# A change to a kernel

A Trainium2 kernel in Tile for eight cores. Each change is traced through the code before it is run; then its result is given, and at the end why.

## The inputs

From the reference program:

~~~python
D_MODEL = 2048
BATCH = 1
SEQ = 512
DEPTH = 1
MIX_WIDTH = D_MODEL
CONV_CH = MIX_WIDTH // 2
CONV_GROUPS = 8
CONV_K = 31
GDN_HEAD_DIM = 128
GDN_V_HEADS = (MIX_WIDTH // 2) // GDN_HEAD_DIM
GDN_QK_HEADS = GDN_V_HEADS // 2
GDN_K_WIDTH = GDN_QK_HEADS * GDN_HEAD_DIM
GDN_V_WIDTH = GDN_V_HEADS * GDN_HEAD_DIM
SHORT_CONV_K = 4
CHUNK = 64
D_FF = ((8 * D_MODEL // 3 + 255) // 256) * 256
FFN_CONV_K = 3
EPS = 1e-6
IN_WIDTH = 2 * CONV_CH + 2 * GDN_K_WIDTH + 2 * GDN_V_WIDTH + 2 * GDN_V_HEADS
kernel_name = "hymba_style_conformer_conv_gated_deltanet_convffn"
_drawn_inputs = setup_float32
def setup_float32(seed: int = 0) -> dict:
    key = jax.random.key(0)
    ks = jax.random.split(key, 24)
    L = DEPTH
    def nrm(k, shape, scale):
        return jax.random.normal(k, shape, jnp.float32) * scale
    dt = jnp.exp(jax.random.uniform(ks[10], (L, GDN_V_HEADS), jnp.float32,
                                    np.log(1e-3).astype(np.float32), np.log(1e-1).astype(np.float32)))
    return {
        "x": nrm(ks[0], (BATCH, SEQ, D_MODEL), 1.0),
        "mix_norm_g": 1.0 + nrm(ks[1], (L, D_MODEL), 0.02),
        "w_in": nrm(ks[2], (L, D_MODEL, IN_WIDTH), D_MODEL ** -0.5),
        "conv_dw_w": nrm(ks[3], (L, CONV_K, CONV_CH), CONV_K ** -0.5),
        "conv_dw_b": nrm(ks[4], (L, CONV_CH), 0.02),
        "conv_ln_g": 1.0 + nrm(ks[5], (L, CONV_CH), 0.02),
        "conv_ln_b": nrm(ks[6], (L, CONV_CH), 0.02),
        "conv_pw_w": nrm(ks[7], (L, CONV_CH, CONV_CH), CONV_CH ** -0.5),
        "conv_pw_b": nrm(ks[8], (L, CONV_CH), 0.02),
        "gdn_conv_w": nrm(ks[9], (L, SHORT_CONV_K, 2 * GDN_K_WIDTH + GDN_V_WIDTH), SHORT_CONV_K ** -0.5),
        "gdn_a_log": jnp.log(jax.random.uniform(ks[11], (L, GDN_V_HEADS), jnp.float32, 1.0, 16.0)),
        "gdn_dt_bias": dt + jnp.log(-jnp.expm1(-dt)),
        "gdn_norm_g": 1.0 + nrm(ks[12], (L, GDN_HEAD_DIM), 0.02),
        "w_out": nrm(ks[13], (L, MIX_WIDTH, D_MODEL), MIX_WIDTH ** -0.5),
        "ffn_norm_g": 1.0 + nrm(ks[14], (L, D_MODEL), 0.02),
        "w_up": nrm(ks[15], (L, D_MODEL, 2 * D_FF), D_MODEL ** -0.5),
        "ffn_conv_w": nrm(ks[16], (L, FFN_CONV_K, D_FF), FFN_CONV_K ** -0.5),
        "ffn_conv_b": nrm(ks[17], (L, D_FF), 0.02),
        "w_down": nrm(ks[18], (L, D_FF, D_MODEL), D_FF ** -0.5),
        "final_norm_g": 1.0 + nrm(ks[19], (D_MODEL,), 0.02),
    }
def setup_float32(seed=0):
    import zlib
    import numpy as np
    out = dict(_drawn_inputs(seed))
    spreads = {}
    factors = {'mix_norm_g': 3.407,
     'conv_dw_b': 19.443,
     'conv_ln_g': 44.416,
     'conv_ln_b': 52.816,
     'conv_pw_b': 35.264,
     'gdn_norm_g': 7.378,
     'ffn_norm_g': 11.71,
     'ffn_conv_b': 16.857,
     'final_norm_g': 8.491}
    for name, (base, spread) in spreads.items():
        noise = np.random.default_rng([zlib.crc32(name.encode()), seed]).standard_normal(out[name].shape)
        drawn = base * np.exp(spread * noise) if base else spread * noise
        out[name] = __import__('jax').numpy.asarray(drawn.astype(out[name].dtype))
    for name, factor in factors.items():
        out[name] = (out[name] * factor).astype(out[name].dtype)
    return out
def setup_inputs():
    return {k: jnp.asarray(v).astype(jnp.bfloat16) for k, v in setup_float32(0).items()}
~~~

## The kernel

This version passes the check below. Parts that the changes do not touch are left out, as marked.

~~~python
from concourse import mybir
import concourse.bass as bass
BF = mybir.dt.bfloat16
F32 = mybir.dt.float32
I32 = mybir.dt.int32
ALU = mybir.AluOpType
ACTF = mybir.ActivationFunctionType
GRP = [list(range(8))]
EPS = 1e-6
AX8 = ("core_a", "core_b", "hbm")
def input_shard_spec():
    return {
        "ffn_norm_g": (None, AX8),
        "conv_dw_w": (None, None, AX8),
        "conv_dw_b": (None, AX8),
        "conv_ln_g": (None, AX8),
        "conv_ln_b": (None, AX8),
        "conv_pw_w": (None, None, AX8),
        "conv_pw_b": (None, AX8),
        "w_out": (None, None, AX8),
        "ffn_conv_w": (None, None, AX8),
        "ffn_conv_b": (None, AX8),
        "w_down": (None, AX8, None),
    }
def kernel(tc, ins, outs):
    nc = tc.nc
    out = outs[0]
    PE, DVE, ACT, POOL, SP = nc.tensor, nc.vector, nc.scalar, nc.gpsimd, nc.sync
    with tc.sbuf_pool(name="keep", bufs=1) as kp, tc.psum_pool(name="ps", bufs=1) as pp:
        mix_cm = tc.sbuf_pool(name="mix", bufs=1)
        mp = mix_cm.__enter__()
        def T(shape, dt=BF, name=None, pool=None, tag=None, bufs=None):
            kw = {}
            if tag is not None:
                kw["tag"] = tag
            if bufs is not None:
                kw["bufs"] = bufs
            return (pool or mp).tile(shape, dt, name=name, **kw)
        def PS(shape, dt=F32, name=None, tag="ps", bufs=4):
            return pp.tile(shape, dt, name=name, tag=tag, bufs=bufs)
        def sync_dep(inst, on, why):
            tc.add_manual_dep(inst.ins, on.ins.name, mybir.DependencyInfo(mybir.DependencyClass.Sync, mybir.DependencyReason.DATA),
                              reason=why)
# ... lines 44 to 59 left out
        def xs(t, c):
            return x2[c // 2][:, t, c % 2, :]
        def ld_w(dst, off, rows=slice(0, 2048)):
            return SP.dma_start(out=dst, in_=win[rows, off].rearrange("(k p) c -> p k c", p=128))
        def rsqrt(dst, src, scale):
            n = dst.shape[0]
            ACT.activation(dst, src, ACTF.Ln, scale=scale, bias=epst[0:n])
            ACT.activation(dst, dst, ACTF.Exp, scale=-0.5)
        xg = T([128, 16, 512], name="xg")
        ss = T([128, 4, 4], F32, name="ss")
        with tc.manual_schedule():
# ... lines 71 to 129 left out
            tmpm = T([128, 4, 128], name="tmpm", tag="A1")
            def lm(ls):
                for l in ls:
                    DVE.tensor_scalar(tmpm[:, l % 4, :], yl[:], float(1 << l), -1.0, ALU.is_ge, ALU.mult)
                for l in ls:
                    DVE.scalar_tensor_tensor(lmask[:, l, :], yl[:], float(2 << l), tmpm[:, l % 4, :], ALU.is_lt, ALU.mult)
# ... lines 136 to 148 left out
            def row_rstd():
                DVE.tensor_reduce(sst[:], ss[:], mybir.AxisListType.X, ALU.add)
                rsqrt(rst[:], sst[:], 1.0 / 2048)
                for c in range(4):
                    DVE.tensor_scalar(dgt[:, c, :], identf[:], rst[:, c:c + 1], None, ALU.mult)
            def row_bcast():
                for c in range(4):
                    PE.matmul(psr[:, c * 128:(c + 1) * 128], onesf[:], dgt[:, c, :], start=True, stop=True)
# ... lines 157 to 159 left out
            for c in range(4):
# ... lines 161 to 184 left out
                if c == 1:
# ... lines 186 to 189 left out
                    for i in range(4):
                        DVE.tensor_scalar(dgs[:, i, :], identb[:], prmA[:, i:i + 1], None, ALU.mult)
                if c == 2:
                    pstc = PS([128, 31], BF, name="pstc")
                    PE.transpose(pstc[:], prmc[:], identb[0:31, 0:31])
                    prmC = T([128, 31], F32, name="prmC")
                    ACT.copy(prmC[:], pstc[:])
            row_bcast()
            for i in range(4, 8):
                DVE.tensor_scalar(dgs[:, i, :], identb[:], prmA[:, i:i + 1], None, ALU.mult)
            dgw = T([128, 31, 128], name="dgw", tag="x0")
            for i in range(31):
                POOL.tensor_scalar(dgw[:, i, :], cmat[:], prmC[:, i:i + 1], None, ALU.mult)
        wvz = T([128, 16, 2, 128], name="wvz", tag="w2")
        ld_w(wvz[:, :, 0, :], bass.ds(pid * 128 + 3072, 128))
        ld_w(wvz[:, :, 1, :], bass.ds(pid * 128 + 4096, 128))
        wpw = T([128, 8, 128], name="wpw")
        SP.dma_start(out=wpw[:], in_=ins["conv_pw_w"][0].rearrange("(k p) c -> p k c", p=128))
        xr = T([128, 4, 256], name="xr")
        SP.dma_start(out=xr[:], in_=ins["x"][0, :, bass.ds(pid * 256, 256)].rearrange("(t p) c -> p t c", p=128))
        wo = T([128, 16, 256], name="wo", tag="w1")
        chain = [SP.dma_start(out=wo[:, 8 * i:8 * i + 8], in_=ins["w_out"][0, 1024 * i:1024 * i + 1024, :].rearrange(
            "(k p) c -> p k c", p=128)) for i in range(2)]
        POOL.memset(prm3[:], 0.0)
        SP.dma_start(out=prm3[0:2, :], in_=ins["ffn_norm_g"][0].rearrange("(r c) -> r c", c=128))
        for w in range(3):
            SP.dma_start(out=prm3[2 + 5 * w:7 + 5 * w, :],
                         in_=ins["ffn_conv_w"][0, w, 0:640].rearrange("(r c) -> r c", c=128))
        SP.dma_start(out=prm3[17:22, :], in_=ins["ffn_conv_b"][0, 0:640].rearrange("(r c) -> r c", c=128))
        SP.dma_start(out=prm3[22:25, 0:64], in_=ins["ffn_conv_w"][0, :, 640:704])
        SP.dma_start(out=prm3[25:26, 0:64], in_=ins["ffn_conv_b"][:, 640:704])
        g8 = T([8, 256], name="g8")
        SP.dma_start(out=g8[:], in_=ins["final_norm_g"][:].rearrange("(q f) -> q f", q=8))
        wup = T([128, 16, 2, 704], name="wup", pool=kp)
        wupt = T([128, 16, 2, 64], name="wupt", pool=kp)
        for k in range(0, 16, 2):
            rows = slice(k * 128, (k + 2) * 128)
            for s in range(2):
                d = SP.dma_start(out=wup[:, k:k + 2, s, :],
                                 in_=ins["w_up"][0, rows, bass.ds(pid * 704 + 5632 * s, 704)].rearrange(
                                     "(k p) c -> p k c", p=128))
                sync_dep(d, chain[-2], "few loads in flight, so that exchanges do not queue behind them")
                chain.append(d)
        ENG = {mybir.EngineType.PE, mybir.EngineType.Activation, mybir.EngineType.DVE}
        man = tc.manual_schedule(engines=ENG)
        man.__enter__()
        def clampy(src, nm, n=512):
            y = T([128, n], name=f"y{nm}", tag="YC", bufs=2)
            DVE.tensor_scalar(y[:], src, -43.0, None, ALU.max)
            return y
        def sig1(y, nm, n=512):
            e = T([128, n], F32, name=f"e{nm}", tag="f32", bufs=5)
            ACT.activation(e[:], y[:], ACTF.Exp, scale=-1.0)
            return e
        def sig2(e):
            ACT.activation(e[:], e[:], ACTF.Ln, bias=1.0)
        def sig3(e, nm, n=512):
            g = T([128, n], name=f"g{nm}", tag="SG", bufs=2)
            ACT.activation(g[:], e[:], ACTF.Exp, scale=-1.0)
            return g
        def sigm(y, nm, n=512):
            e = sig1(y, nm, n)
            sig2(e)
            return sig3(e, nm, n)
        def scaled(psrc, nm):
            buf = T([128, 515], name=f"cb{nm}")
            DVE.memset(buf[:, 0:3], 0.0)
            DVE.tensor_tensor(buf[:, 3:515], psrc[:], rsb[:], ALU.mult)
            return buf
        def short_conv(buf, d0, nm, t0=0, n=512):
            pc = PS([128, n], name=f"pc{nm}")
            for j in range(4):
                PE.matmul(pc[:], dgs[:, d0 + j, :], buf[:, t0 + j:t0 + j + n], start=(j == 0), stop=(j == 3))
            return pc
        class Proj:
            def __init__(self, w, s, nm):
                self.w, self.s, self.nm, self.p = w, s, nm, None
            def go(self, k0, k1):
                if self.p is None:
                    self.p = PS([128, 512], name=f"pj{self.nm}", tag="acc", bufs=3)
                for k in range(k0, k1):
                    PE.matmul(self.p[:], self.w[:, k, self.s, :], xg[:, k, :], start=(k == 0), stop=(k == 15))
        pg, pa = Proj(wag, 1, "g"), Proj(wag, 0, "a")
        pv, pz = Proj(wvz, 0, "v"), Proj(wvz, 1, "z")
# ... lines 274 to 308 left out
        lnb = T([128, 4], F32, name="lnb")
# ... lines 310 to 314 left out
        pgr = PS([128, 4, 128], name="pgr", tag="acc", bufs=3)
# ... lines 316 to 318 left out
        gc = T([128, 4], F32, name="gc")
# ... lines 320 to 323 left out
        dif = T([128, 4, 128], F32, name="dif", tag="f32", bufs=5)
        for h in range(2):
# ... lines 326 to 333 left out
            pnk.append(t_)
            pg.go(10 + 3 * h, 13 + 3 * h)
            if h == 0:
                DVE.tensor_tensor(dif[:], pgr[:], gc[:].unsqueeze(2).to_broadcast([128, 4, 128]), ALU.subtract)
        lnb4 = lnb[:].unsqueeze(2).to_broadcast([128, 4, 128])
        dmx = T([128, 4, 128], F32, name="dmx", tag="f32", bufs=5)
        DVE.scalar_tensor_tensor(dmx[:], dif[:], 0.0, lnb4, ALU.max, ALU.subtract)
        for h in range(2):
            t_ = T([128, 256], F32, name=f"rk{h}", tag="f32", bufs=5)
            ACT.activation(t_[:], pnk[h][:], ACTF.Ln, bias=epst[:])
            rk.append(t_)
        for h in range(2):
            ACT.activation(rk[h][:], rk[h][:], ACTF.Exp, scale=-0.5)
        for h in range(2):
            DVE.scalar_tensor_tensor(kn[:, 2 * h:2 * h + 2, :].rearrange("p c f -> p (c f)"), sk[h][:], 1.0, rk[h][:], ALU.mult, ALU.mult)
        dB = T([128, 4, 128], name="dB")
        ACT.activation(dB[:], dmx[:], ACTF.Exp, scale=-1.0)
        pa.go(0, 2)
        pkk = PS([128, 4, 128], name="pkk")
        lb = T([128, 4, 128], name="lb")
        nl = T([128, 7, 4, 128], name="nl", tag="x1")
        idb2 = identb[:].unsqueeze(1).to_broadcast([128, 2, 128])
        ptt = PS([128, 4, 128], BF, name="ptt")
        tn = [T([128, 2, 128], name=f"tn0{h}", tag=f"tn{h}", bufs=2) for h in range(2)]
        tt = [T([128, 2, 128], name=f"tt0{h}", tag=f"tt{h}", bufs=2) for h in range(2)]
        def level_mask(l, h):
            cs = slice(2 * h, 2 * h + 2)
            DVE.tensor_tensor(nl[:, l, cs], lb[:, cs], lmask[:, l, :].unsqueeze(1).to_broadcast([128, 2, 128]), ALU.mult)
        for h in range(2):
            cs = slice(2 * h, 2 * h + 2)
            for c in (2 * h, 2 * h + 1):
                PE.matmul(pkk[:, c, :], kn[:, c, :], kn[:, c, :], start=True, stop=True)
            pa.go(2 + 2 * h, 4 + 2 * h)
            DVE.tensor_tensor(lb[:, cs], pkk[:, cs], dB[:, cs], ALU.mult)
            level_mask(0, h)
            DVE.tensor_tensor(tn[h][:], nl[:, 0, cs], idb2, ALU.add)
        for h in range(2):
            cs = slice(2 * h, 2 * h + 2)
            for c in range(2):
                PE.transpose(ptt[:, 2 * h + c, :], tn[h][:, c, :], identb[:])
            pa.go(6 + 2 * h, 8 + 2 * h)
            ACT.copy(tt[h][:], ptt[:, cs])
            level_mask(1, h)
        lm((4, 5, 6))
        for i in range(8, 12):
            DVE.tensor_scalar(dgs[:, i, :], identb[:], prmA[:, i:i + 1], None, ALU.mult)
        ag = T([128, 512], name="ag", tag="A2")
        DVE.tensor_tensor(ag[:], pg.p[:], rsb[:], ALU.mult)
        eag = sig1(clampy(ag[:], "a"), "a")
        fac = T([128, 4, 4], F32, name="fac")
        DVE.tensor_copy(fac[:, 0, :], lnb[:])
        DVE.tensor_tensor(fac[:, 1, :], lnb[:], gc[:], ALU.add)
        DVE.tensor_copy(fac[:, 3, :], pgr[:, :, 127])
        DVE.tensor_tensor(fac[:, 2, :], fac[:, 3, :], gc[:], ALU.subtract)
        fill = []
        def later(fn, cost=0.0):
            fill.append((cost, fn))
        def F(us):
            while fill and us > 0:
                cost, fn = fill.pop(0)
                fn()
                us -= cost
            while fill and fill[0][0] == 0.0:
                fill.pop(0)[1]()
        def mm(pj, k0, k1):
            for k in range(k0, k1):
                later(lambda k=k: pj.go(k, k + 1), 0.263)
        V = {}
        def conv_in():
            sig2(eag)
            th = sig3(eag, "a")
            av = T([128, 512], name="av", tag="A1")
            DVE.tensor_tensor(av[:], pa.p[:], rsb[:], ALU.mult)
            ub = T([128, 542], name="ub")
            DVE.memset(ub[:, 0:30], 0.0)
            DVE.tensor_tensor(ub[:, 30:542], th[:], av[:], ALU.mult)
            V["ub"] = ub
        def gate_factors():
            ef = T([128, 4, 4], F32, name="ef")
            ACT.activation(ef[:], fac[:], ACTF.Exp)
            eg = T([128, 4, 128], name="eg")
            ACT.activation(eg[:], pgr[:], ACTF.Exp)
            dmn = T([128, 4, 128], F32, name="dmn", tag="f32", bufs=5)
            DVE.tensor_scalar(dmn[:], dif[:], 0.0, None, ALU.min)
            dT = T([128, 4, 128], name="dT")
            ACT.activation(dT[:], dmn[:], ACTF.Exp)
            DVE.tensor_tensor(dT[:], dT[:], minc[:].unsqueeze(1).to_broadcast([128, 4, 128]), ALU.mult)
            V.update(ef=ef, eg=eg, dT=dT)
        prm = T([128, 5], F32, name="prm")
        cb = T([128, 1], F32, name="cb")
        def col(i):
            return prm[:, i:i + 1]
        def conv_par():
            pstb = PS([128, 5], BF, name="pstb")
            PE.transpose(pstb[:], prmb[:], identb[0:5, 0:5])
            DVE.tensor_copy(prm[:], pstb[:])
            dwb = T([128, 1], name="dwb")
            DVE.tensor_copy(dwb[:], pstb[:, 0:1])
            V["dwb"] = dwb
        def conv_par2():
            dwb = V["dwb"]
            pcb = PS([128, 1], name="pcb")
            PE.matmul(pcb[:], cmat[:], dwb[:], start=True, stop=True)
            DVE.tensor_copy(cb[:], pcb[:])
        pus = {}
        def conv_mm(h, j):
            if j == 0:
                pus[h] = PS([128, 256], name=f"pu{h}", tag="acc", bufs=3)
            PE.matmul(pus[h][:], dgw[:, j, :], V["ub"][:, j + 256 * h:j + 256 * h + 256], start=(j == 0), stop=(j == 30))
        def gather(dst, src, stream, pat="R p f -> S p R f"):
            with tc.collective(replica_groups=GRP, shared_outs=[dst], sems=1, stream=stream) as cc:
                inc = cc.remote_dma_broadcast_einops(dst, src, remote_sem=cc.sems[0], repeat=pat)
                cc.wait_inc(cc.sems[0], inc, acquire=[dst])
        uall = T([128, 8, 512], name="uall", tag="w0")
        aall = T([128, 8, 512], name="aall", tag="x0")
        oall = T([128, 8, 512], name="oall", tag="x1")
        def tail(h):
            W = {}
            def s1():
                W["sq"] = T([128, 256], name=f"sqc{h}", tag="SQ", bufs=2)
                ACT.activation(W["sq"][:], pus[h][:], ACTF.Square, bias=cb[:])
            def s2():
                pvr = PS([128, 256], name=f"pvr{h}")
                PE.matmul(pvr[:], onesm[:], W["sq"][:], start=True, stop=True)
                W["rl"] = T([128, 256], F32, name=f"rl{h}", tag="f32", bufs=5)
                rsqrt(W["rl"][:], pvr[:], 1.0)
            def s3():
                un = T([128, 256], F32, name=f"un{h}", tag="f32", bufs=5)
                DVE.scalar_tensor_tensor(un[:], pus[h][:], cb[:], W["rl"][:], ALU.add, ALU.mult)
                DVE.tensor_scalar(un[:], un[:], col(1), col(2), ALU.mult, ALU.add)
                W["un"] = un
                W["y"] = clampy(un[:], f"u{h}", 256)
            def s4():
                W["g"] = sigm(W["y"], f"u{h}", 256)
            def s5():
                um = T([128, 256], name=f"umine{h}")
                DVE.tensor_tensor(um[:], W["un"][:], W["g"][:], ALU.mult)
                gather(uall[:, :, h * 256:(h + 1) * 256], um[:], f"u{h}")
            return s1, s2, s3, s4, s5
        def pointwise(h):
            tk = slice(h * 256, (h + 1) * 256)
            pp_ = PS([128, 256], name=f"pp{h}", tag="acc", bufs=3)
            for k in range(8):
                PE.matmul(pp_[:], wpw[:, k, :], uall[:, k, tk], start=(k == 0), stop=(k == 7))
            am = T([128, 256], name=f"amine{h}")
            ACT.activation(am[:], pp_[:], ACTF.Identity, bias=col(3))
            gather(aall[:, :, tk], am[:], f"a{h}")
        def kt():
            pkt = PS([128, 4, 128], BF, name="pkt")
            for c in range(4):
                PE.transpose(pkt[:, c, :], kn[:, c, :], identb[:])
            kT = T([128, 4, 128], name="kT", tag="YC", bufs=2)
            ACT.copy(kT[:], pkt[:])
            V["kbg"] = T([128, 4, 128], name="kbg")
            V["kd"] = T([128, 4, 128], name="kd")
            for c in range(4):
                DVE.tensor_scalar(V["kbg"][:, c, :], kT[:, c, :], V["ef"][:, 1, c:c + 1], None, ALU.mult)
            for c in range(4):
                DVE.tensor_scalar(V["kd"][:, c, :], kT[:, c, :], V["ef"][:, 2, c:c + 1], None, ALU.mult)
        def v1():
            V["vb0"] = scaled(pv.p, "v")
        def v2():
            V["pcv"] = short_conv(V["vb0"], 8, "v")
            V["yv"] = clampy(V["pcv"][:], "v")
        def v3():
            g = sigm(V["yv"], "v")
            V["vs"] = T([128, 512], name="sv")
            DVE.tensor_tensor(V["vs"][:], V["pcv"][:], g[:], ALU.mult)
        def v4():
            pvt = PS([128, 4, 128], BF, name="pvt")
            for c in range(4):
                PE.transpose(pvt[:, c, :], V["vs"][:, c * 128:(c + 1) * 128], identb[:])
            V["vb"] = T([128, 4, 128], name="vb")
            for c in range(4):
                DVE.tensor_scalar(V["vb"][:, c, :], pvt[:, c, :], V["ef"][:, 0, c:c + 1], None, ALU.mult)
        def q2():
            V["pcq"] = short_conv(qb, 4, "q")
            V["yq"] = clampy(V["pcq"][:], "q")
        def q3():
            g = sigm(V["yq"], "q")
            V["qs"] = T([128, 512], name="sq")
            DVE.tensor_tensor(V["qs"][:], V["pcq"][:], g[:], ALU.mult)
            V["sqq"] = T([128, 512], name="sqq", tag="SQ", bufs=2)
            DVE.tensor_tensor(V["sqq"][:], V["qs"][:], V["qs"][:], ALU.mult)
        def q4():
            pn = PS([128, 512], name="pnq")
            PE.matmul(pn[:], onesb[:, 0:128], V["sqq"][:], start=True, stop=True)
            r = T([128, 512], F32, name="rq", tag="f32", bufs=5)
            rsqrt(r[:], pn[:], 1.0)
            V["qn"] = T([128, 4, 128], name="qn")
            DVE.scalar_tensor_tensor(V["qn"][:].rearrange("p c f -> p (c f)"), V["qs"][:], 128.0 ** -0.5, r[:], ALU.mult, ALU.mult)
        def q5():
            pqk = PS([128, 4, 128], name="pqk")
            for c in range(4):
                PE.matmul(pqk[:, c, :], kn[:, c, :], V["qn"][:, c, :], start=True, stop=True)
            V["qk"] = T([128, 4, 128], name="qk")
            DVE.tensor_tensor(V["qk"][:], pqk[:], V["dT"][:], ALU.mult)
            V["qg"] = T([128, 4, 128], name="qg")
            DVE.tensor_tensor(V["qg"][:], V["qn"][:], V["eg"][:], ALU.mult)
        zs = T([128, 512], name="zs")
        def z1():
            V["zz"] = T([128, 512], name="zz", tag="A2")
            DVE.tensor_tensor(V["zz"][:], pz.p[:], rsb[:], ALU.mult)
            V["yz"] = clampy(V["zz"][:], "z")
        def z2():
            DVE.tensor_tensor(zs[:], V["zz"][:], sigm(V["yz"], "z")[:], ALU.mult)
        t0, t1 = tail(0), tail(1)
        def cm(h, j0, j1):
            for j in range(j0, j1):
                later(lambda j=j: conv_mm(h, j), 0.131)
        prf = T([128, 26], F32, name="prf", pool=kp)
        gfin = T([128, 256], name="gfin", pool=kp)
        bsum = T([128, 128], F32, name="bsum", pool=kp)
        def ffn_par():
            pst3 = PS([128, 26], BF, name="pst3")
            PE.transpose(pst3[:], prm3[:], identb[0:26, 0:26])
            DVE.tensor_copy(prf[:], pst3[:])
            selq = T([128, 128], name="selq")
            xm = T([128, 128], I32, name="xm")
            DVE.tensor_scalar(xm[:], ii[:], 7, None, ALU.bitwise_and)
            DVE.tensor_tensor(selq[:], xm[:], jj[:], ALU.is_equal)
            pgf = PS([128, 256], name="pgf")
            PE.matmul(pgf[:], selq[0:8, :], g8[:], start=True, stop=True)
            ACT.copy(gfin[:], pgf[:])
            DVE.tensor_scalar(bsum[:], xo[:], 8.0, None, ALU.is_lt)
        x1g, ssr, xres, p1s, xbs = [], [], [], [], []
        def wo_a(h, m, k0, k1):
            if m == 0 and k0 == 0:
                p1s.append(PS([128, 2, 256], name=f"p1{h}", tag="acc", bufs=3))
            p1, tk = p1s[h], slice(h * 256, (h + 1) * 256)
            if k0 == 0:
                for t in range(2):
                    PE.matmul(p1[:, m, t * 128:(t + 1) * 128], xr[:, 2 * h + t, m * 128:(m + 1) * 128], identb[:],
                              start=(m == 0 and t == 0), stop=False, skip_group_check=True)
            for k in range(k0, k1):
                PE.matmul(p1[:, m, :], wo[:, k, m * 128:(m + 1) * 128], aall[:, k, tk], start=False, stop=False,
                          skip_group_check=True)
        def wo_o(h):
            p1, tk = p1s[h], slice(h * 256, (h + 1) * 256)
            for m in range(2):
                for k in range(8):
                    PE.matmul(p1[:, m, :], wo[:, 8 + k, m * 128:(m + 1) * 128], oall[:, k, tk], start=False,
                              stop=(k == 7), skip_group_check=True)
            xb = T([128, 2, 256], name=f"xb{h}", pool=kp)
            xgm = T([128, 2, 256], name=f"xgm{h}", pool=kp)
            sqx = T([128, 2, 256], name=f"sqx{h}", tag="SQ", bufs=2)
            for m in range(2):
                DVE.tensor_copy(xb[:, m, :], p1[:, m, :])
            for m in range(2):
                DVE.tensor_scalar(xgm[:, m, :], xb[:, m, :], prf[:, m:m + 1], None, ALU.mult)
            ACT.activation(sqx[:], xb[:], ACTF.Square)
            xbs.append(xb)
            pss = PS([1, 256], name=f"pss{h}")
            ssm = T([1, 256], F32, name=f"ssm{h}", pool=kp)
            xgh = T([128, 8, 512], name=f"xgh{h}", pool=kp)
            ssh = T([8, 256], F32, name=f"ssh{h}", pool=kp)
            x1g.append(xgh)
            ssr.append(ssh)
            def rest():
                for m in range(2):
                    PE.matmul(pss[:], onesb[:, 0:1], sqx[:, m, :], start=(m == 0), stop=(m == 1))
                DVE.tensor_copy(ssm[:], pss[:])
                with tc.collective(replica_groups=GRP, shared_outs=[xgh[:], ssh[:]], sems=1, stream=f"x{h}") as cc:
                    inc = cc.remote_dma_broadcast_einops(xgh[:], xgm[:].rearrange("p m t -> p (m t)"), remote_sem=cc.sems[0],
                                                         repeat="R p f -> S p R f")
                    inc += cc.remote_dma_broadcast_einops(ssh[:], ssm[:], remote_sem=cc.sems[0], repeat="R p t -> S (R p) t")
                    cc.wait_inc(cc.sems[0], inc, acquire=[xgh[:], ssh[:]])
            return rest
        later(q2, 1.05)
        mm(pa, 10, 16)
        later(conv_in)
        mm(pv, 0, 2)
        later(q3)
        mm(pv, 2, 4)
        later(conv_par, 0.1)
        later(gate_factors)
        mm(pv, 4, 8)
        later(conv_par2, 0.05)
        cm(0, 0, 15)
        later(q4, 0.27)
        cm(0, 15, 31)
        later(t0[0])
        cm(1, 0, 6)
        later(t0[1], 0.13)
        cm(1, 6, 14)
        later(t0[2])
        later(kt, 0.27)
        cm(1, 14, 20)
        later(t0[3])
        cm(1, 20, 31)
        later(t0[4])
        later(t1[0])
        mm(pv, 8, 10)
        later(t1[1], 0.13)
        mm(pv, 10, 14)
        later(t1[2])
        mm(pv, 14, 16)
        later(t1[3])
        later(v1)
        later(q5, 0.27)
        mm(pz, 0, 4)
        later(t1[4])
        later(v2, 1.05)
        mm(pz, 4, 10)
        later(v3)
        mm(pz, 10, 16)
        later(z1)
        later(lambda: pointwise(0), 1.05)
        later(v4, 0.27)
        later(ffn_par, 0.3)
        for l in range(1, 7):
            m2, tn2, tt2 = [], [], []
            for h in range(2):
                pm = PS([128, 2, 128], name=f"pm{l}{h}")
                for c in range(2):
                    PE.matmul(pm[:, c, :], nl[:, l, 2 * h + c, :], tt[h][:, c, :], start=True, stop=True)
                m = T([128, 2, 128], name=f"m2{l}{h}", tag=f"m2{h}", bufs=2)
                (DVE.tensor_copy if h == 0 else ACT.copy)(m[:], pm[:])
                m2.append(m)
            if l < 6:
# ... lines 654 to 656 left out
            for h in range(2):
                p = PS([128, 2, 128], name=f"pt{l}{h}")
                for c in range(2):
                    PE.matmul(p[:, c, :], tn[h][:, c, :], m2[h][:, c, :], start=True, stop=False)
                    PE.matmul(p[:, c, :], identb[:], tt[h][:, c, :], start=False, stop=True)
                t_ = T([128, 2, 128], name=f"tt{l}{h}", tag=f"tt{h}", bufs=2)
                ACT.copy(t_[:], p[:])
                tt2.append(t_)
                if l < 6:
# ... lines 666 to 668 left out
                    t_ = T([128, 2, 128], name=f"tn{l}{h}", tag=f"tn{h}", bufs=2)
                    DVE.tensor_tensor(t_[:], p[:], tn[h][:], ALU.add)
                    tn2.append(t_)
            F(0.6)
            tt = tt2
            tn = tn2
        def tts(c):
            return tt[c // 2][:, c % 2, :]
        F(1000.0)
        ef, kbg, kd, vb, qk, qg = (V[n] for n in ("ef", "kbg", "kd", "vb", "qk", "qg"))
        pu2 = PS([128, 4, 128], name="pu2")
        for c in range(4):
            PE.matmul(pu2[:, c, :], tts(c), vb[:, c, :], start=True, stop=True)
        uu = T([128, 4, 128], name="uu")
        ACT.copy(uu[:], pu2[:])
        pw_ = PS([128, 4, 128], name="pw_")
        for c in range(4):
            PE.matmul(pw_[:, c, :], tts(c), kbg[:, c, :], start=True, stop=True)
        wt = T([128, 4, 128], name="wt")
        DVE.tensor_copy(wt[:], pw_[:])
        pwT = PS([128, 4, 128], name="pwT")
        for c in range(4):
            PE.matmul(pwT[:, c, :], kbg[:, c, :], tts(c), start=True, stop=True)
        pointwise(1)
        nwT = T([128, 4, 128], name="nwT")
        ACT.activation(nwT[:], pwT[:], ACTF.Copy, scale=-1.0)
        pA = PS([128, 3, 128], name="pA")
        for c in range(1, 3):
            PE.matmul(pA[:, c, :], wt[:, c, :], kd[:, c, :], start=True, stop=True)
        aT = T([128, 3, 128], name="aT")
        for c in range(1, 3):
            DVE.scalar_tensor_tensor(aT[:, c, :], identf[:], ef[:, 3, c:c + 1], pA[:, c, :], ALU.mult, ALU.subtract)
        st = T([128, 4, 128], name="st")
        pvn = [PS([128, 2, 128], name=f"pvn{h}") for h in range(2)]
        po = [PS([128, 2, 128], name=f"po{h}") for h in range(2)]
        vn = [T([128, 2, 128], name=f"vn{h}") for h in range(2)]
        def vnew(c):
            PE.matmul(pvn[c // 2][:, c % 2, :], tts(c), vb[:, c, :], start=True, stop=(c == 0))
            if c > 0:
                PE.matmul(pvn[c // 2][:, c % 2, :], nwT[:, c, :], st[:, c, :], start=False, stop=True)
        def outp(c):
            PE.matmul(po[c // 2][:, c % 2, :], vn[c // 2][:, c % 2, :], qk[:, c, :], start=True, stop=(c == 0))
            if c > 0:
                PE.matmul(po[c // 2][:, c % 2, :], st[:, c, :], qg[:, c, :], start=False, stop=True)
        O = [{}, {}]
        def norm1(h):
            osq = T([128, 256], name=f"osq{h}", tag="SQ", bufs=2)
            ACT.activation(osq[:], po[h][:].rearrange("p c f -> p (c f)"), ACTF.Square)
            pos = PS([128, 256], name=f"pos{h}")
            PE.matmul(pos[:], onesm[:], osq[:], start=True, stop=True)
            ro = T([128, 256], F32, name=f"ro{h}", tag="f32", bufs=5)
            rsqrt(ro[:], pos[:], 1.0)
            O[h]["ro"] = ro
        def norm2(h):
            tk = slice(h * 256, (h + 1) * 256)
            rz = T([128, 256], F32, name=f"rz{h}", tag="f32", bufs=5)
            DVE.scalar_tensor_tensor(rz[:], O[h]["ro"][:], col(4), zs[:, tk], ALU.mult, ALU.mult)
            om = T([128, 256], name=f"omine{h}")
            DVE.tensor_tensor(om[:], po[h][:].rearrange("p c f -> p (c f)"), rz[:], ALU.mult)
            gather(oall[:, :, tk], om[:], f"o{h}")
        for c in range(3):
            pS = PS([128, 128], name=f"pS{c}")
            PE.matmul(pS[:], kd[:, c, :], uu[:, c, :], start=True, stop=(c == 0))
            if c > 0:
                PE.matmul(pS[:], aT[:, c, :], st[:, c, :], start=False, stop=True)
            DVE.tensor_copy(st[:, c + 1, :], pS[:])
            if c == 0:
                vnew(0)
                wo_a(0, 0, 0, 4)
            if c == 1:
                vnew(1)
                ACT.copy(vn[0][:], pvn[0][:])
                wo_a(0, 0, 4, 8)
        outp(0)
        outp(1)
        vnew(2)
        vnew(3)
        ACT.copy(vn[1][:], pvn[1][:])
        wo_a(0, 1, 0, 6)
        norm1(0)
        outp(2)
        outp(3)
        z2()
        norm2(0)
        norm1(1)
        wo_a(0, 1, 6, 8)
        norm2(1)
        wo_a(1, 0, 0, 8)
        rest0 = wo_o(0)
        wo_a(1, 1, 0, 8)
        rest0()
        wo_o(1)()
        man.__exit__(None, None, None)
        mix_cm.__exit__(None, None, None)
        late_cm = tc.sbuf_pool(name="late", bufs=1, reuse_waits="tile")
# ... lines 764 to 769 left out
        def rstd2(h):
            pr2 = PS([128, 256], name=f"pr2{h}")
            PE.matmul(pr2[:], onesf[0:8, :], ssr[h][:], start=True, stop=True)
            r2 = T([128, 256], F32, name=f"r2{h}", pool=lp)
            rsqrt(r2[:], pr2[:], 1.0 / 2048)
            rs2.append(r2)
        def up(h, m):
            M = 128 if m < 5 else 64
            gu = gus[m]
            o = h * 256
            def xk(k):
                return x1g[h][:, k // 2, (k % 2) * 256:(k % 2 + 1) * 256]
            if m < 5:
                pgu = PS([128, 2, 256], name=f"pgu{h}{m}", tag="acc", bufs=3)
                for s in range(2):
                    for k in range(16):
                        PE.matmul(pgu[:, s, :], wup[:, k, s, m * 128:m * 128 + 128], xk(k),
                                  start=(k == 0), stop=(k == 15), skip_group_check=True)
                if m == 0:
                    rstd2(h)
                DVE.tensor_tensor(gu[:, :, 2 + o:258 + o], pgu[:], rs2[h][:].unsqueeze(1).to_broadcast([128, 2, 256]), ALU.mult)
            else:
                pgu = PS([128, 256], name=f"pgu{h}{m}", tag="acc", bufs=3)
                for k in range(16):
                    PE.matmul(pgu[:], wupt[:, k].rearrange("p s f -> p (s f)"), xk(k), start=(k == 0), stop=(k == 15))
                for s in range(2):
                    ps_ = slice(64 * s, 64 * s + 64)
                    DVE.tensor_tensor(gu[0:64, s, 2 + o:258 + o], pgu[ps_, :], rs2[h][ps_, :], ALU.mult)
            if m < 5:
                ws = [prf[0:M, 2 + 5 * w + m:3 + 5 * w + m] for w in range(3)]
                bb = prf[0:M, 17 + m:18 + m]
            else:
                ws = [prf[0:M, 22 + w:23 + w] for w in range(3)]
                bb = prf[0:M, 25:26]
            c1 = T([128, 256], name=f"c1{h}{m}", pool=lp, tag="c1", bufs=2)
            c2 = T([128, 256], name=f"c2{h}{m}", pool=lp, tag="c2", bufs=2)
            DVE.tensor_scalar(c1[0:M], gu[0:M, 0, o:o + 256], ws[0], bb, ALU.mult, ALU.add)
            DVE.scalar_tensor_tensor(c2[0:M], gu[0:M, 0, o + 1:o + 257], ws[1], c1[0:M], ALU.mult, ALU.add)
            c3 = T([128, 256], name=f"c3{h}{m}", pool=lp, tag="c3", bufs=2)
            DVE.scalar_tensor_tensor(c3[0:M], gu[0:M, 0, o + 2:o + 258], ws[2], c2[0:M], ALU.mult, ALU.add)
            e = T([128, 256], F32, name=f"fe{h}{m}", pool=lp, tag="fe", bufs=2)
            c5 = T([128, 256], name=f"c5{h}{m}", pool=lp, tag="c5", bufs=2)
            DVE.tensor_scalar(c5[0:M], c3[0:M], -43.0, None, ALU.max)
            ACT.activation(e[0:M], c5[0:M], ACTF.Exp, scale=-1.0)
            ACT.activation(e[0:M], e[0:M], ACTF.Ln, bias=1.0)
            sl = T([128, 256], name=f"sl{h}{m}", pool=lp, tag="sl", bufs=2)
            ACT.activation(sl[0:M], e[0:M], ACTF.Exp, scale=-1.0)
            c4 = T([128, 256], name=f"c4{h}{m}", pool=lp, tag="c4", bufs=2)
            DVE.tensor_tensor(c4[0:M], c3[0:M], gu[0:M, 1, 2 + o:258 + o], ALU.mult)
            DVE.tensor_tensor(act[0:M, m, o:o + 256], sl[0:M], c4[0:M], ALU.mult)
        def down(t):
            part = T([128, 2048], name=f"part{t}", pool=lp, tag="part", bufs=2)
            for cc4 in range(4):
                cs = slice(cc4 * 512, (cc4 + 1) * 512)
                pd = PS([128, 512], name=f"pd{t}{cc4}", tag="acc", bufs=3)
                for k in range(6):
                    M = 128 if k < 5 else 64
# ... lines 827 to 837 left out
        def final(t, red):
            y = T([128, 256], F32, name=f"y{t}", pool=lp, tag="y", bufs=2)
            DVE.tensor_tensor(y[:], red[:], xres[t // 2][:, t % 2, :], ALU.add)
            jk = T([128, 256], name=f"jk{t}", pool=lp, tag="jk", bufs=2)
            sy = T([128, 1], F32, name=f"sy{t}", pool=lp, tag="sy", bufs=2)
            ACT.activation(jk[:], y[:], ACTF.Square, accum_out=sy[:])
            pf = PS([128, 1], name=f"pf{t}")
            PE.matmul(pf[:], bsum[:], sy[:], start=True, stop=True)
# ... lines 846 to 850 left out
            with tc.collective(replica_groups=GRP, shared_outs=[ev[:]], sems=1, stream=f"f{t}") as cc:
                inc = cc.remote_dma_broadcast_einops(ev[:], fo[:], remote_sem=cc.sems[0], repeat="R p f -> S p R f")
                cc.wait_inc(cc.sems[0], inc, acquire=[ev[:]])
            (SP if t % 2 == 0 else ACT).dma_start(
                out=out[0, t * 128:(t + 1) * 128, :].rearrange("(r j) (q f) -> (j q) r f", j=16, q=8), in_=ev[:])
        wdn = T([128, 6, 2048], name="wdn", pool=lp)
        up(0, 0)
        DVE.tensor_copy(wupt[:], wup[:, :, :, 640:704])
        for h in range(2):
            xb = xbs[h]
            pxt = PS([128, 2, 256], BF, name=f"pxt{h}")
            for t in range(2):
                for m in range(2):
                    PE.transpose(pxt[:, t, m * 128:(m + 1) * 128], xb[:, m, t * 128:(t + 1) * 128], identb[:])
            xrow = T([128, 2, 256], name=f"xrow{h}", pool=kp)
            gate = ACT.copy(xrow[:], pxt[:])
            xrs = T([128, 2, 256], name=f"xrs{h}", pool=kp)
            with tc.collective(replica_groups=GRP, shared_outs=[xrs[:]], sems=1, stream=f"r{h}") as cc:
# ... lines 869 to 871 left out
            xres.append(xrs)
        for ks_, src in (((slice(0, 128), slice(0, 3)), ins["w_down"][0, 0:384, :].rearrange("(k p) c -> p k c", p=128)),
                         ((slice(0, 128), slice(3, 5)), ins["w_down"][0, 384:640, :].rearrange("(k p) c -> p k c", p=128)),
                         ((slice(0, 64), 5), ins["w_down"][0, 640:704, :])):
            wd = SP.dma_start(out=wdn[ks_[0], ks_[1], :], in_=src)
            sync_dep(wd, gate, "keep the queues free for the exchanges")
        for m in range(1, 6):
            up(0, m)
# ... lines 880 to 891 left out
~~~

## The check

Each version is built for the chip and then run in the instruction-level simulator with its race detector on. The run must end, and the outputs must be finite and agree with the reference within bounds. A version can fail by a data race, a semaphore race, a deadlock, NaN or inf, wrong values, a read of memory that it has not written, or a refusal by the build. The simulator fills memory that was never written with NaN and refuses most reads of bytes that still belong to an earlier tile. Tile gives a tile its slot at its first write; tiles of one tag take their slots in the order in which the code first writes them, while other ready work may be reordered; a deadlock over slots is found when the kernel is built.

## Change 1, to the kernel above

~~~diff
--- before.py
+++ after.py
@@ -207,9 +207,6 @@
         SP.dma_start(out=wpw[:], in_=ins["conv_pw_w"][0].rearrange("(k p) c -> p k c", p=128))
         xr = T([128, 4, 256], name="xr")
         SP.dma_start(out=xr[:], in_=ins["x"][0, :, bass.ds(pid * 256, 256)].rearrange("(t p) c -> p t c", p=128))
-        wo = T([128, 16, 256], name="wo", tag="w1")
-        chain = [SP.dma_start(out=wo[:, 8 * i:8 * i + 8], in_=ins["w_out"][0, 1024 * i:1024 * i + 1024, :].rearrange(
-            "(k p) c -> p k c", p=128)) for i in range(2)]
         POOL.memset(prm3[:], 0.0)
         SP.dma_start(out=prm3[0:2, :], in_=ins["ffn_norm_g"][0].rearrange("(r c) -> r c", c=128))
         for w in range(3):
@@ -220,6 +217,7 @@
         SP.dma_start(out=prm3[25:26, 0:64], in_=ins["ffn_conv_b"][:, 640:704])
         g8 = T([8, 256], name="g8")
         SP.dma_start(out=g8[:], in_=ins["final_norm_g"][:].rearrange("(q f) -> q f", q=8))
+        chain = []
         wup = T([128, 16, 2, 704], name="wup", pool=kp)
         wupt = T([128, 16, 2, 64], name="wupt", pool=kp)
         for k in range(0, 16, 2):
@@ -228,8 +226,14 @@
                 d = SP.dma_start(out=wup[:, k:k + 2, s, :],
                                  in_=ins["w_up"][0, rows, bass.ds(pid * 704 + 5632 * s, 704)].rearrange(
                                      "(k p) c -> p k c", p=128))
-                sync_dep(d, chain[-2], "few loads in flight, so that exchanges do not queue behind them")
+                if len(chain) > 1:
+                    sync_dep(d, chain[-2], "few loads in flight, so that exchanges do not queue behind them")
                 chain.append(d)
+        wo = T([128, 16, 256], name="wo", tag="x0")
+        def load_wo():
+            for i in range(2):
+                SP.dma_start(out=wo[:, 8 * i:8 * i + 8], in_=ins["w_out"][0, 1024 * i:1024 * i + 1024, :].rearrange(
+                    "(k p) c -> p k c", p=128))
         ENG = {mybir.EngineType.PE, mybir.EngineType.Activation, mybir.EngineType.DVE}
         man = tc.manual_schedule(engines=ENG)
         man.__enter__()
@@ -350,7 +354,7 @@
         ACT.activation(dB[:], dmx[:], ACTF.Exp, scale=-1.0)
         pa.go(0, 2)
         pkk = PS([128, 4, 128], name="pkk")
-        lb = T([128, 4, 128], name="lb")
+        lb = T([128, 4, 128], name="lb", tag="lb")
         nl = T([128, 7, 4, 128], name="nl", tag="x1")
         idb2 = identb[:].unsqueeze(1).to_broadcast([128, 2, 128])
         ptt = PS([128, 4, 128], BF, name="ptt")
@@ -374,17 +378,6 @@
             pa.go(6 + 2 * h, 8 + 2 * h)
             ACT.copy(tt[h][:], ptt[:, cs])
             level_mask(1, h)
-        lm((4, 5, 6))
-        for i in range(8, 12):
-            DVE.tensor_scalar(dgs[:, i, :], identb[:], prmA[:, i:i + 1], None, ALU.mult)
-        ag = T([128, 512], name="ag", tag="A2")
-        DVE.tensor_tensor(ag[:], pg.p[:], rsb[:], ALU.mult)
-        eag = sig1(clampy(ag[:], "a"), "a")
-        fac = T([128, 4, 4], F32, name="fac")
-        DVE.tensor_copy(fac[:, 0, :], lnb[:])
-        DVE.tensor_tensor(fac[:, 1, :], lnb[:], gc[:], ALU.add)
-        DVE.tensor_copy(fac[:, 3, :], pgr[:, :, 127])
-        DVE.tensor_tensor(fac[:, 2, :], fac[:, 3, :], gc[:], ALU.subtract)
         fill = []
         def later(fn, cost=0.0):
             fill.append((cost, fn))
@@ -399,26 +392,45 @@
             for k in range(k0, k1):
                 later(lambda k=k: pj.go(k, k + 1), 0.263)
         V = {}
-        def conv_in():
-            sig2(eag)
-            th = sig3(eag, "a")
+        def sig_steps(key, y, n=512):
+            def a():
+                V["e" + key] = sig1(y(), key, n)
+            def b():
+                sig2(V["e" + key])
+            def c():
+                V["g" + key] = sig3(V["e" + key], key, n)
+            return a, b, c
+        def ag_in():
+            V["ag"] = T([128, 512], name="ag", tag="A2")
+            DVE.tensor_tensor(V["ag"][:], pg.p[:], rsb[:], ALU.mult)
+            V["yag"] = clampy(V["ag"][:], "a")
+        def ub_in():
             av = T([128, 512], name="av", tag="A1")
             DVE.tensor_tensor(av[:], pa.p[:], rsb[:], ALU.mult)
             ub = T([128, 542], name="ub")
             DVE.memset(ub[:, 0:30], 0.0)
-            DVE.tensor_tensor(ub[:, 30:542], th[:], av[:], ALU.mult)
+            DVE.tensor_tensor(ub[:, 30:542], V["ga"][:], av[:], ALU.mult)
             V["ub"] = ub
-        def gate_factors():
-            ef = T([128, 4, 4], F32, name="ef")
-            ACT.activation(ef[:], fac[:], ACTF.Exp)
-            eg = T([128, 4, 128], name="eg")
-            ACT.activation(eg[:], pgr[:], ACTF.Exp)
-            dmn = T([128, 4, 128], F32, name="dmn", tag="f32", bufs=5)
-            DVE.tensor_scalar(dmn[:], dif[:], 0.0, None, ALU.min)
-            dT = T([128, 4, 128], name="dT")
-            ACT.activation(dT[:], dmn[:], ACTF.Exp)
-            DVE.tensor_tensor(dT[:], dT[:], minc[:].unsqueeze(1).to_broadcast([128, 4, 128]), ALU.mult)
-            V.update(ef=ef, eg=eg, dT=dT)
+        def facs():
+            fac = T([128, 4, 4], F32, name="fac")
+            DVE.tensor_copy(fac[:, 0, :], lnb[:])
+            DVE.tensor_copy(fac[:, 3, :], pgr[:, :, 127])
+            DVE.tensor_tensor(fac[:, 1, :], lnb[:], gc[:], ALU.add)
+            DVE.tensor_tensor(fac[:, 2, :], fac[:, 3, :], gc[:], ALU.subtract)
+            V["ef"] = T([128, 4, 4], F32, name="ef")
+            ACT.activation(V["ef"][:], fac[:], ACTF.Exp)
+            V["dmn"] = T([128, 4, 128], F32, name="dmn", tag="dmn")
+            DVE.tensor_scalar(V["dmn"][:], dif[:], 0.0, None, ALU.min)
+        def eg_():
+            V["eg"] = T([128, 4, 128], name="eg")
+            ACT.activation(V["eg"][:], pgr[:], ACTF.Exp)
+        def dT_():
+            V["dT"] = T([128, 4, 128], name="dT")
+            ACT.activation(V["dT"][:], V["dmn"][:], ACTF.Exp)
+            DVE.tensor_tensor(V["dT"][:], V["dT"][:], minc[:].unsqueeze(1).to_broadcast([128, 4, 128]), ALU.mult)
+        def dgs_v():
+            for i in range(8, 12):
+                DVE.tensor_scalar(dgs[:, i, :], identb[:], prmA[:, i:i + 1], None, ALU.mult)
         prm = T([128, 5], F32, name="prm")
         cb = T([128, 1], F32, name="cb")
         def col(i):
@@ -445,7 +457,7 @@
                 inc = cc.remote_dma_broadcast_einops(dst, src, remote_sem=cc.sems[0], repeat=pat)
                 cc.wait_inc(cc.sems[0], inc, acquire=[dst])
         uall = T([128, 8, 512], name="uall", tag="w0")
-        aall = T([128, 8, 512], name="aall", tag="x0")
+        aall = T([128, 8, 512], name="aall", tag="w1")
         oall = T([128, 8, 512], name="oall", tag="x1")
         def tail(h):
             W = {}
@@ -495,10 +507,6 @@
         def v2():
             V["pcv"] = short_conv(V["vb0"], 8, "v")
             V["yv"] = clampy(V["pcv"][:], "v")
-        def v3():
-            g = sigm(V["yv"], "v")
-            V["vs"] = T([128, 512], name="sv")
-            DVE.tensor_tensor(V["vs"][:], V["pcv"][:], g[:], ALU.mult)
         def v4():
             pvt = PS([128, 4, 128], BF, name="pvt")
             for c in range(4):
@@ -509,10 +517,12 @@
         def q2():
             V["pcq"] = short_conv(qb, 4, "q")
             V["yq"] = clampy(V["pcq"][:], "q")
+        def v3():
+            V["vs"] = T([128, 512], name="sv")
+            DVE.tensor_tensor(V["vs"][:], V["pcv"][:], V["gv"][:], ALU.mult)
         def q3():
-            g = sigm(V["yq"], "q")
             V["qs"] = T([128, 512], name="sq")
-            DVE.tensor_tensor(V["qs"][:], V["pcq"][:], g[:], ALU.mult)
+            DVE.tensor_tensor(V["qs"][:], V["pcq"][:], V["gq"][:], ALU.mult)
             V["sqq"] = T([128, 512], name="sqq", tag="SQ", bufs=2)
             DVE.tensor_tensor(V["sqq"][:], V["qs"][:], V["qs"][:], ALU.mult)
         def q4():
@@ -549,7 +559,7 @@
             PE.transpose(pst3[:], prm3[:], identb[0:26, 0:26])
             DVE.tensor_copy(prf[:], pst3[:])
             selq = T([128, 128], name="selq")
-            xm = T([128, 128], I32, name="xm")
+            xm = T([128, 128], I32, name="xm", tag="lb")
             DVE.tensor_scalar(xm[:], ii[:], 7, None, ALU.bitwise_and)
             DVE.tensor_tensor(selq[:], xm[:], jj[:], ALU.is_equal)
             pgf = PS([128, 256], name="pgf")
@@ -580,7 +590,7 @@
             for m in range(2):
                 DVE.tensor_copy(xb[:, m, :], p1[:, m, :])
             for m in range(2):
-                DVE.tensor_scalar(xgm[:, m, :], xb[:, m, :], prf[:, m:m + 1], None, ALU.mult)
+                V["gate"] = DVE.tensor_scalar(xgm[:, m, :], xb[:, m, :], prf[:, m:m + 1], None, ALU.mult)
             ACT.activation(sqx[:], xb[:], ACTF.Square)
             xbs.append(xb)
             pss = PS([1, 256], name=f"pss{h}")
@@ -599,48 +609,27 @@
                     inc += cc.remote_dma_broadcast_einops(ssh[:], ssm[:], remote_sem=cc.sems[0], repeat="R p t -> S (R p) t")
                     cc.wait_inc(cc.sems[0], inc, acquire=[xgh[:], ssh[:]])
             return rest
-        later(q2, 1.05)
-        mm(pa, 10, 16)
-        later(conv_in)
-        mm(pv, 0, 2)
-        later(q3)
-        mm(pv, 2, 4)
-        later(conv_par, 0.1)
-        later(gate_factors)
-        mm(pv, 4, 8)
-        later(conv_par2, 0.05)
-        cm(0, 0, 15)
-        later(q4, 0.27)
-        cm(0, 15, 31)
-        later(t0[0])
-        cm(1, 0, 6)
-        later(t0[1], 0.13)
-        cm(1, 6, 14)
-        later(t0[2])
-        later(kt, 0.27)
-        cm(1, 14, 20)
-        later(t0[3])
-        cm(1, 20, 31)
-        later(t0[4])
-        later(t1[0])
-        mm(pv, 8, 10)
-        later(t1[1], 0.13)
-        mm(pv, 10, 14)
-        later(t1[2])
-        mm(pv, 14, 16)
-        later(t1[3])
-        later(v1)
-        later(q5, 0.27)
-        mm(pz, 0, 4)
-        later(t1[4])
-        later(v2, 1.05)
-        mm(pz, 4, 10)
-        later(v3)
-        mm(pz, 10, 16)
-        later(z1)
-        later(lambda: pointwise(0), 1.05)
-        later(v4, 0.27)
-        later(ffn_par, 0.3)
+        def put(*items):
+            for it in items:
+                if callable(it):
+                    later(it)
+                elif callable(it[0]):
+                    later(*it)
+                elif it[0] is conv_in:
+                    cm(*it[1:])
+                else:
+                    mm(*it)
+        conv_in = object()
+        a3, q3s, v3s = (sig_steps("a", lambda: V["yag"]), sig_steps("q", lambda: V["yq"]), sig_steps("v", lambda: V["yv"]))
+        put((q2, 1.05), ag_in, (pa, 10, 12), a3[0], (pa, 12, 14), facs, lambda: lm((4, 5, 6)), (pa, 14, 16), a3[1], (pv, 0, 2), a3[2], ub_in,
+            (pv, 2, 5), q3s[0], eg_, (pv, 5, 7), q3s[1], (pv, 7, 9), q3s[2], dgs_v, (pv, 9, 11), q3,
+            (pv, 11, 13), (q4, 0.27), (pv, 13, 16), v1, dT_, (conv_par, 0.1), (conv_in, 0, 0, 4), (v2, 1.05),
+            (conv_par2, 0.05), (conv_in, 0, 4, 8), v3s[0], (conv_in, 0, 8, 12), v3s[1], (conv_in, 0, 12, 16), v3s[2],
+            (conv_in, 0, 16, 20), v3, (kt, 0.27), (conv_in, 0, 20, 26), (v4, 0.27), (conv_in, 0, 26, 31), t0[0],
+            (conv_in, 1, 0, 4), (q5, 0.27), (conv_in, 1, 4, 6), (t0[1], 0.13), (conv_in, 1, 6, 14), t0[2],
+            (conv_in, 1, 14, 20), t0[3], (conv_in, 1, 20, 28), t0[4], (conv_in, 1, 28, 31), load_wo, t1[0], (pz, 0, 3),
+            (t1[1], 0.13), (pz, 3, 7), t1[2], (pz, 7, 10), t1[3], (pz, 10, 14), t1[4], (pz, 14, 16), z1,
+            (lambda: pointwise(0), 1.05), z2, (ffn_par, 0.3))
         for l in range(1, 7):
             m2, tn2, tt2 = [], [], []
             for h in range(2):
@@ -674,7 +663,9 @@
             tn = tn2
         def tts(c):
             return tt[c // 2][:, c % 2, :]
-        F(1000.0)
+        need = v4
+        while any(it[1] is need for it in fill) or any(it[1] is q5 for it in fill):
+            F(0.1)
         ef, kbg, kd, vb, qk, qg = (V[n] for n in ("ef", "kbg", "kd", "vb", "qk", "qg"))
         pu2 = PS([128, 4, 128], name="pu2")
         for c in range(4):
@@ -689,9 +680,10 @@
         pwT = PS([128, 4, 128], name="pwT")
         for c in range(4):
             PE.matmul(pwT[:, c, :], kbg[:, c, :], tts(c), start=True, stop=True)
-        pointwise(1)
+        F(0.8)
         nwT = T([128, 4, 128], name="nwT")
         ACT.activation(nwT[:], pwT[:], ACTF.Copy, scale=-1.0)
+        F(0.5)
         pA = PS([128, 3, 128], name="pA")
         for c in range(1, 3):
             PE.matmul(pA[:, c, :], wt[:, c, :], kd[:, c, :], start=True, stop=True)
@@ -734,25 +726,30 @@
             DVE.tensor_copy(st[:, c + 1, :], pS[:])
             if c == 0:
                 vnew(0)
-                wo_a(0, 0, 0, 4)
+                F(0.5)
             if c == 1:
                 vnew(1)
                 ACT.copy(vn[0][:], pvn[0][:])
-                wo_a(0, 0, 4, 8)
+                F(0.5)
+        F(0.3)
         outp(0)
         outp(1)
         vnew(2)
         vnew(3)
         ACT.copy(vn[1][:], pvn[1][:])
-        wo_a(0, 1, 0, 6)
+        F(0.6)
         norm1(0)
         outp(2)
         outp(3)
-        z2()
+        F(0.6)
         norm2(0)
         norm1(1)
-        wo_a(0, 1, 6, 8)
+        F(0.8)
         norm2(1)
+        F(1000.0)
+        pointwise(1)
+        for m in range(2):
+            wo_a(0, m, 0, 8)
         wo_a(1, 0, 0, 8)
         rest0 = wo_o(0)
         wo_a(1, 1, 0, 8)
@@ -855,7 +852,9 @@
                 out=out[0, t * 128:(t + 1) * 128, :].rearrange("(r j) (q f) -> (j q) r f", j=16, q=8), in_=ev[:])
         wdn = T([128, 6, 2048], name="wdn", pool=lp)
         up(0, 0)
-        DVE.tensor_copy(wupt[:], wup[:, :, :, 640:704])
+        wt_i = DVE.tensor_copy(wupt[:], wup[:, :, :, 640:704])
+        tc.add_manual_dep(wt_i.ins, V["gate"].ins.name, mybir.DependencyInfo(mybir.DependencyClass.NoSync, mybir.DependencyReason.DATA),
+                          reason="its load comes late")
         for h in range(2):
             xb = xbs[h]
             pxt = PS([128, 2, 256], BF, name=f"pxt{h}")
~~~

### Trace

1. Hunks in order.
   - `wo` and its two loads leave the early SP stream. `chain` starts empty, with a `len(chain) > 1` guard.
   - `wo` returns under tag `x0`, filled by `load_wo()`.
   - `lb` gets tag `lb`.
   - The straight-line `lm((4, 5, 6))`, `dgs` 8..11, `ag`, `eag` and `fac` code before the loop goes. It becomes `ag_in`, `facs`, `dgs_v`, `sig_steps` and a lambda for `lm`; `eg_` and `dT_` come from `gate_factors`.
   - `aall` moves from tag `x0` to `w1`.
   - `v3` and `q3` take `V["gv"]` and `V["gq"]`.
   - `xm` takes tag `lb`, and `V["gate"]` is recorded.
   - The `later` list becomes one `put(...)`.
   - `F(1000.0)` after the loop becomes a `while` that stops once `v4` and `q5` are out.
   - Small `F` calls are spread over the state recurrence; the direct `z2()` goes and `F(1000.0)` now follows `norm2(1)`.
   - `pointwise(1)` and all `wo_a` move after that.
   - The `wupt` copy gets a NoSync edge.

2. `chain`: for k=0, s=0 and s=1 the list has length 0 and 1, so no dependency. At k=2, s=0 it has length 2 and `chain[-2]` is the first load. At k=14, s=1 it has length 15. No index goes out of range.

3. Tag `x0`: `dgw` is read by `conv_mm` up to `(conv_in, 1, 28, 31)`, and `load_wo` is the next item. The first write of `wo` is therefore written after the last read of `dgw`. `wo` is read only in `wo_a` and `wo_o`, which are after `F(1000.0)`. This closes.

4. Tag `w1`: `aall` is first written by `pointwise(0)`. Which tile held `w1` before is in left-out lines; the base gave this slot to `wo`, loaded through Tile's own waits. If it is a projection weight, the last such reads are `(pa, 14, 16)` or `(pz, 14, 16)`, both earlier in `put` than `pointwise(0)`.

5. Tag `acc`, bufs=3: `pg.p`, `pgr` and `pa.p` are live before the loop. `ag_in` ends `pg.p` before `(pv, 0, 2)` needs a slot. `ub_in` ends `pa.p`, and `eg_` ends `pgr`, both before `pus[0]`. `v1` ends `pv.p` before `pus[1]`. `t0[2]` ends `pus[0]` before `pz`, and `z1` ends `pz.p` before `pointwise(0)`. No cycle shows here.

6. Tags `YC`, `SG`, `f32`: `yq` and `yag` fill two `YC` slots. `a3[0]` and `q3s[0]` read them before `yv` and `kT`. `ga`, `gq` and `gv` are each read before two later `SG` writes. `dif` is read for the last time in `facs`; with `dmx`, `rk0`, `rk1` and `ea` after it, `eq` is the fifth later tile and comes after `facs`. This closes.

7. `put` dispatch: a bare function is callable, `(fn, cost)` has a callable first item, `(conv_in, h, j0, j1)` matches the sentinel, and a `Proj` tuple goes to `mm`. `fill` holds `(cost, fn)`, so `it[1] is need` compares functions. Sound.

8. Does `lm((4, 5, 6))` still precede its use? `F(0.6)` by hand. l=1: `q2` takes 1.05, leaving -0.45, then the zero-cost `ag_in`. l=2: pa 10 leaves 0.337, pa 11 leaves 0.074, `a3[0]`, pa 12 leaves -0.189. l=3: pa 13 leaves 0.337, `facs`, then `lm`. So, counting only the printed `F(0.6)` calls, `lm` is emitted at the end of iteration 3. Iteration 4 opens with `PE.matmul(pm[:, c, :], nl[:, l, 2 * h + c, :], ...)`, so `nl[:, 4]` has to be written earlier. No printed line between that `F` and that matmul writes it. The remaining places are left-out lines 654-656 and 666-668, which come before the `F`. The exact lines are left out, so this is a strong suspicion that slice 4 of `lmask` is read before its write, not the deciding point.

9. Is `zs` written before it is read? The only writer is `z2`: `DVE.tensor_tensor(zs[:], V["zz"][:], sigm(...)...)`. It is now only in `put`, after `(lambda: pointwise(0), 1.05)`. The reader is `norm2`: `DVE.scalar_tensor_tensor(rz[:], O[h]["ro"][:], col(4), zs[:, tk], ...)`.
   - After the loop, the `while` drains only until `q5` is popped. `v4` is earlier in the list. Since `q5` costs 0.27 against a budget of 0.1, the call that pops it goes negative at once. The next item, `(conv_in, 1, 4, 6)`, is not free, so draining stops there.
   - Remaining before `z2`: conv taps 4..30 of half 1, 27 × 0.131 = 3.54; `t1[1]` 0.13; pz 16 × 0.263 = 4.21; `pointwise(0)` 1.05. That is about 8.9.
   - Budget before `norm2(0)`: 0.8 + 0.5, then 0.5 at c=0, 0.5 at c=1, then 0.3, 0.6, 0.6, a sum of 3.8. Each call overshoots by less than one item, under 0.27, so seven calls give less than 5.7.
   - 5.7 is below 7.88, where even pz ends. `z1` has not been emitted either.

10. Does anything else fill `zs` first? `zs = T([128, 512], name="zs")` only declares it, and there is no memset. `norm2(1)` follows one more `F(0.8)`, for at most about 6.8 in all, still short. `F(1000.0)` is after it. In program order both halves of `zs` are read first and written later, and Tile's dependencies follow traced accesses, so no wait can repair that order. The removed direct `z2()` was the line that put the write ahead of `norm2(0)`.

11. Remaining places. `prm` for `col(4)` is written in `conv_par`, long before. `xm` over `lb` (512 of 1024 bytes) comes after the last mask. `V["gate"]` is set before `up(0, 0)`. `pointwise(1)` follows both halves' `um` gathers. These close.

12. Weighing: slot order and tags show no cycle. The read of `zs` in `norm2` ahead of its sole writer follows from printed numbers on every schedule, since DVE is under the manual schedule. The probable early read of `lmask` slice 4 is of the same kind. The forecast is a read of memory never written.

Verdict before the run: it reads memory that it has not written, or goes out of bounds (chance of passing: 3 in 100).

### Result

The version read memory that it had not written, or went out of bounds.

~~~text
concourse.bass_interp.WorkerFailure: Worker process crashed during simulation: 1 (exit code 1), 2 (exit code 1), 3 (exit code 1), 4 (exit code 1), 5 (exit code 1), 6 (exit code 1), 7 (exit code 1), 8 (exit code 1)
Worker 1 raised RuntimeError: Attempt to read data for sbuf tensor zs_687 (id: 111) accessed memory that's uninitialized
(The other workers' errors are in this exception's `raised`, and on stderr.)
~~~

## Trying a fix

Step 9 found this: the uninitialized zs_687 in the message is zs, read by norm2(0) while its only writer z2 still waits in fill. Draining fill before outp(0) supplies the write for both halves, and before po and ro tiles hold slots.

~~~diff
--- before.py
+++ after.py
@@ -732,5 +732,5 @@
                 ACT.copy(vn[0][:], pvn[0][:])
                 F(0.5)
-        F(0.3)
+        F(1000.0)
         outp(0)
         outp(1)
~~~

The queue now empties through pz, z1, pointwise(0), z2 and ffn_par before either norm2. The added ps tiles pvr1, pst3 and pgf come before po0, so four slots suffice even in strict rotation; the f32 tiles likewise precede ro0. No buffer grows. The later F calls find an empty list. What may still show is a race on the moved tags x0 and w1, or a wrong value the crash hid; DVE reads up to norm2 already ran cleanly. Chance of passing: 82 in 100.

The patched version passed the check.

The run confirms that draining `fill` before `outp(0)` puts `z2` ahead of `norm2(0)`; the patched version was not run on a chip. It cures the fault with more order than needed: all remaining `pz` steps, `pointwise(0)` and `ffn_par` now precede `outp(0)`. The four later `F` calls find an empty list, so the change's interleaving from `outp(0)` on is given up. The slot arguments were not tested alone.

## Why change 1 failed

The rule: Tile orders a read after those writes that are traced before it, so a tile's writer has to be emitted ahead of its first reader. The kernel before the change emptied `fill` with `F(1000.0)` after the loop, which put `z1` out, and then called `z2()` directly before `norm2(0)`.

A chip would be harmed too: `om` would be scaled by whatever bytes lay there, since the code puts the gate's write later (not run).

The trace in hindsight. The forecast was right for the right cause. Steps 9 and 10 decided it; their budgets recount to 3.8, 5.7 and 6.8. Step 9's list of what remains leaves out `(t0[1], 0.13)`, which comes after `q5`, so its 8.9 should be about 9.06 and its 7.88 about 8.0. The shortfall is only larger.

Step 4, "or `(pz, 14, 16)`": `pz` reads `wvz`, whose printed tag is `w2`, so it cannot hold `w1`.

Step 8's suspicion, repeated in step 12 as "probable early read of `lmask` slice 4", rested on left-out lines. The patched version keeps that `put` order and passes, so the check found no such fault; what protects the slice is not printed. Step 4's earlier holder of `w1` is likewise left out.

To carry over. When a direct call moves into a cost-budgeted filler list, add up the costs ahead of the item and compare them with the budgets spent before its first reader, each call's overshoot included. A full drain placed after that reader does not protect that read.
